# A change to a kernel

A Trainium2 kernel in raw Bass. Each change is traced through the code before it is run; then its result is given, and at the end why.

## The inputs

From the reference program:

~~~python
D_MODEL = 1024
BATCH = 1
SEQ = 256
DEPTH = 2
HEAD_DIM = 64
N_HEADS_A = 8
N_HEADS_B = 8
D_A = N_HEADS_A * HEAD_DIM
D_B = N_HEADS_B * HEAD_DIM
D_MIX = D_A + D_B
D_IN = 4 * D_A + 4 * D_B
SPLIT_POINTS = (D_A, 2 * D_A, 3 * D_A, 4 * D_A,
                4 * D_A + D_B, 4 * D_A + 2 * D_B, 4 * D_A + 3 * D_B)
DILATED_PATTERNS = ((128, 1), (512, 4), (2048, 16))
MOBA_BLOCK = 256
MOBA_TOPK = 3
MOBA_QCHUNK = 128
ROPE_THETA = 500000.0
ROPE_DIM = HEAD_DIM // 4
RMS_EPS = 1e-6
NEG_INF = -1e30
GRID_W = 64
CTX_LEN = 256
N_SUB = 3
D_FF = 2816
NA_HEADS = 8
NA_HEAD_DIM = 64
NA_KH = 8
NA_KW = 16
ML_HEADS = 4
ML_HEAD_DIM = 128
ML_CHUNK = 128
ROPE_THETA_2 = 10000.0
SG_CHUNK = 128
SG_WIDTH = 2048
SG_GROUPS = 8
NA_WIDTH = NA_HEADS * NA_HEAD_DIM
ML_WIDTH = ML_HEADS * ML_HEAD_DIM
MIX_WIDTH = NA_WIDTH + ML_WIDTH
N_GATES = 4 * ML_HEADS
P_EVEN = 3 * NA_WIDTH + 4 * ML_WIDTH + N_GATES
N_EVEN = (DEPTH + 1) // 2
N_ODD = DEPTH // 2
EPS = 1e-6
def setup_inputs(seed=0):
    out = dict(first_inputs(seed))
    for name, value in second_inputs(seed + 1).items():
        if name != "x":
            out[name + "_2"] = value
    return out
def setup_inputs(seed=0):
    import zlib
    import numpy as np
    out = dict(_drawn_inputs(seed))
    spreads = {}
    factors = {'pre_norm_gain': 3.022,
     'post_norm_gain': 3.651,
     'b_ada': 2.821,
     'b_mod_2': 2.726,
     'norm_g_2': 2.909,
     'na_rpb_2': 25.931,
     'ml_head_g_2': 22.818,
     'sg_ln_g_2': 8.0,
     'sg_ln_b_2': 41.68,
     'sg_b_s_2': 3.138}
    for name, (base, spread) in spreads.items():
        noise = np.random.default_rng([zlib.crc32(name.encode()), seed]).standard_normal(out[name].shape)
        drawn = base * np.exp(spread * noise) if base else spread * noise
        out[name] = jnp.asarray(drawn.astype(out[name].dtype))
    for name, factor in factors.items():
        out[name] = (out[name] * factor).astype(out[name].dtype)
    return out
~~~

## The kernel

This version passes the check below. Parts that the changes do not touch are left out, as marked.

~~~python
import itertools
from contextlib import ExitStack
import numpy as np
import concourse.bass as bass
from concourse import mybir
F32 = mybir.dt.float32
F32R = mybir.dt.float32r
I32 = mybir.dt.int32
ALU = mybir.AluOpType
ACT = mybir.ActivationFunctionType
AXX = mybir.AxisListType.X
D = 1024
# ... lines 13 to 17 left out
    out, at = {}, 0
# ... lines 19 to 22 left out
CO, NCONST = _offsets(CONST_COLS)
VO, NVEC = _offsets(VEC_COLS)
def shape_constants():
    c = np.zeros((128, NCONST), np.float32)
    def put(name, a):
        o, n = CO[name]
        c[:a.shape[0], o:o + n] = a.reshape(a.shape[0], n)
    put("ident", np.eye(128, dtype=np.float32))
    invf = np.power(np.float32(500000.0), -np.arange(0, 16, 2, dtype=np.float32) / np.float32(16)).astype(np.float32)
    put("invf", np.broadcast_to(invf, (128, 8)))
    fs = np.zeros((8, 2), np.float32)
    fs[0::2, 0] = 1.0
    fs[1::2, 1] = 1.0
    put("fsel", fs)
    put("sel", np.tile(np.eye(8, dtype=np.float32), (5, 1)) * (np.arange(40) // 8 % 4 == 0)[:, None])
    pos = np.arange(256)
    inv = np.power(np.float32(10000.0), -np.arange(32, dtype=np.float32) / np.float32(32)).astype(np.float32)
    ang = np.concatenate([(pos // 64).astype(np.float32)[:, None] * inv,
                          (pos % 64).astype(np.float32)[:, None] * inv], axis=1).astype(np.float32)
    for name, f in (("acos", np.cos), ("asin", np.sin)):
        put(name, f(ang.astype(np.float64)).astype(np.float32).reshape(2, 128, 64).transpose(1, 0, 2))
    col = np.arange(64)
    lo = np.clip(col - 8, 0, 48)
    inw = (col[None, :] >= lo[:, None]) & (col[None, :] < lo[:, None] + 16)
    put("ncm", np.tile(np.where(inw, 0.0, 8 * NEG).astype(np.float32), (2, 1)))
    t = np.arange(256)
    d = t[:, None] - t[None, :]
    count = (((d >= 0) & (d <= 128)).astype(np.int64) + ((d >= 0) & (d % 4 == 0)) + ((d >= 0) & (d % 16 == 0)))
    a = np.where(count > 0, 8 * np.log(np.maximum(count, 1)), 8 * NEG).astype(np.float32)
    b = np.where(d >= 0, 0.0, 8 * NEG).astype(np.float32)
    blk = np.concatenate([a[:128, :128], a[128:, :], b[:128, :128], b[128:, :]], axis=1)
# ... lines 54 to 60 stand in the diff
def weight_tiles():
    out = []
# ... lines 63 to 80 left out
        for kind, g in (("k", 1), ("v", 1), ("g", 0), ("g", 1)):
            rows("w_in", (l,), 0, 8, BASE1[kind] + g * 2048)
        for kc in (0, 4):
# ... lines 84 to 86 left out
    for kind in PROJ2:
        rows("mix_w_in_2", (0,), 0, 8, BASE2[kind])
    for kc in (4, 0):
# ... lines 90 to 99 left out
W_B1, W_F00, W_MX, W_F01, W_F10, W_SG, W_F11, W_ALL = (0, 40), 80, 146, 182, 248, 314, 362, 428
# ... lines 101 to 116 left out
    at = {}
# ... lines 118 to 120 left out
    for first, last, count, of in ((16, 33, 24, 26), (43, 70, 24, 24), (W_F00 + 8, W_MX - 10, 64, 64),
                                   (W_F01 + 4, W_F10 - 10, 32, 32), (W_F10 + 4, W_SG - 10, 24, 24), (W_SG + 5, W_SG + 26, 8, 8)):
# ... lines 123 to 128 left out
NHI, NHX, CTX_FROM, CTX_TO = 6, 2, 72, W_F01
NSLOT, NARENA, NCTX, NXC = 9, 7, 2, 2
def high_buffers():
    where, before, held = [], [], {}
    for n in range(W_ALL):
        free = [b for b in range(NHI + NHX + 1) if b < NHI or b < NHI + NHX and (n < CTX_FROM or n >= W_MX + 30)
# ... lines 135 to 140 left out
HB, HPREV = high_buffers()
def split_times(lead):
    ends = [40, 80, W_MX, W_F01, W_F10, W_SG, W_F11]
    last, n = [], lead
# ... lines 145 to 169 left out
def place_stream():
    kinds = ["base"] * NSLOT + ["arena"] * NARENA + ["ctx"] * NCTX + ["xc"] * NXC
    where, before, free, holder = {}, {}, [-2.0] * len(kinds), {}
# ... lines 173 to 178 left out
        free[s], holder[s] = r, item
    return where, before
ORDER = stream_order()
SLOT, PREV = place_stream()
class Signal:
    def __init__(self, name):
        self.name, self.sem, self.n, self.at, self.known = name, None, 0, {}, False
    def put(self, *what, by=1):
        self.n += by
        assert not self.known or self.at[what] == self.n, (self.name, what)
        assert self.known or what not in self.at, (self.name, what)
        self.at[what] = self.n
        return by
# ... lines 192 to 199 left out
class Engine:
    def __init__(self, e):
        self.e, self.seen = e, {}
    def wait_ge(self, signal, value):
        if value > self.seen.get(signal.name, 0):
            self.seen[signal.name] = value
            self.e.wait_ge(signal.sem, value)
    def mm(self, out, a, b, start, stop):
        return self.e.matmul(out, a, b, start=start, stop=stop)
    def tr(self, out, a, ident):
        return self.e.transpose(out, a, ident)
    def act(self, out, a, f, **kw):
        return self.e.activation(out, a, f, **kw)
    def tt(self, out, a, b, op):
        return self.e.tensor_tensor(out, a, b, op)
# ... lines 215 to 225 left out
    def cp(self, out, a):
        return self.e.tensor_copy(out, a)
# ... lines 228 to 230 left out
        return self.e.reduce_sum(out, a, axis=AXX)
    def memset(self, out, v):
        return self.e.memset(out, v)
    def dma(self, out, a):
        return self.e.dma_start(out, a)
class Bank:
    def __init__(self, ap):
        self.ap, self.till = ap, ()
    def free(self):
        return [(s, s.of(*what)) for s, *what in self.till]
# ... lines 241 to 247 left out
def build(nc, I, out):
    ctx = ExitStack()
    with ctx:
        SB0, SB1 = 16512, 229312
        ctx.enter_context(nc.sbuf_tensor("sb_all", [128, (SB1 - SB0) // 4], F32))
        place = [SB0]
        def sb(name, shape, dt=F32, at=None):
            n = (4 * int(np.prod(shape[1:])) + 31) // 32 * 32
            if at is None:
                at = place[0]
                place[0] += n
            assert at + n <= SB1, (name, at + n - SB1)
            return nc.alloc_sbuf_tensor_at("sb_" + name, shape, dt, offset=at)
        signals = []
        def signal(name):
            s = Signal(name)
            s.sem = ctx.enter_context(nc.semaphore(name))
            signals.append(s)
            return s
        banks2 = [ctx.enter_context(nc.psum_tensor(f"bank{i}", [128, 2, 512], F32)) for i in range(4)]
        bank = [Bank(banks2[i // 2][:, i % 2, :]) for i in range(8)]
        AB, TB, ALLB, HB3 = Ring(bank[:4]), Ring(bank[4:]), Ring(bank), Ring(bank[4:7])
        MS, MP = Ring(bank[4:6]), Ring(bank[6:])
        ring, ring_r = [], []
        def slot(at):
            n = len(ring)
            ring.append(sb(f"w{n}", [128, 2, 512], at=at))
            ring_r.append(sb(f"w{n}r", [128, 2, 512], F32R, at=at))
        for _ in range(NSLOT):
            slot(place[0])
            place[0] += 4096
# ... lines 279 to 284 stand in the diff
        hTh, hTl = hT[:, 0], hT[:, 1]
        HI_ = [sb(f"hi{i}", [128, 2, 512], F32R) for i in range(NHI)]
        HI_ += [sb(f"hi{NHI + i}", [128, 2, 512], F32R, at=ht_at + 8192 + i * 4096) for i in range(NHX)]
        cst = sb("cst", [128, NCONST])
        vec = sb("vec", [128, NVEC])
        rows3 = sb("rows3", [128, 3 * D])
        G = [rows3[:, i * D:(i + 1) * D] for i in range(3)]
        SG = [sb(f"sg{i}", [128, 512]) for i in range(4)]
        tm_at = place[0]
        TM = [sb(f"tm{i}", [128, 512]) for i in range(2)]
# ... lines 295 to 308 left out
        ang, kk = (sb(x, [128, 2, 2, 8]) for x in ("ang", "kk"))
# ... lines 310 to 319 left out
        def at_arena(name, off, shape, dt=F32):
            return sb(name, shape, dt, at=arena_at + 4 * off)
# ... lines 322 to 337 left out
        HI, LO, USED, ACC = signal("high_part"), signal("low_part"), signal("tile_used"), signal("product")
        TRP, SCO, PVS, GBC = signal("transposed"), signal("scores"), signal("weighted"), signal("gate_rows")
# ... lines 340 to 346 stand in the diff
            slot(arena_at + 4 * (5888 + i * 1024))
        for i in range(NCTX):
# ... lines 349 to 351 left out
        def release(item):
            return (USED, USED.of(item[1])) if item[0] == "w" else (MOD, MOD.of("tile", item[1]))
# ... lines 354 to 359 left out
        BANK, ENDED = {}, {}
        def ended(*key):
            s, *what = ENDED.get(key, (USED, -1))
            return s, s.of(*what)
        def done(s, *what):
            return s, s.of(*what)
        def sp_program(e):
            e.dma(crow[:, :], I["cvec"][0:1, :]).then_inc(LD["cb"].sem, LD["cb"].put(0, by=16))
            e.dma(X[:, :, :], I["x"].rearrange("(j p) d -> p j d", p=128)).then_inc(LD["x"].sem, LD["x"].put("x", by=16))
            e.dma(cst[:, 0:136], I["consts"][:, 0:136]).then_inc(LD["cst"].sem, LD["cst"].put(0, by=16))
# ... lines 370 to 375 left out
                    e.dma(cst[:, 136:], I["consts"][:, 136:]).then_inc(LD["cst2"].sem, LD["cst2"].put(0, by=16))
# ... lines 377 to 390 left out
        def act_tick(e, t, last=W_ALL - 1):
            while cursor["hi"] <= min(last, HSPLIT[t]):
                n = cursor["hi"]
                cursor["hi"] += 1
                e.wait_ge(*landed(("w", n)))
                if HB[n] == NHI + NHX:
                    e.wait_ge(*done(PVS, 1, 1, 7))
                if HPREV[n] >= 0:
                    e.wait_ge(*done(USED, HPREV[n]))
                e.act(HI_[HB[n]][:, :, :], ring[SLOT["w", n]][:, :, :], ACT.Copy).then_inc(HI.sem, HI.put(n))
        def dve_tick(e, t, last=W_ALL - 1, vectors=True):
# ... lines 402 to 473 left out
        gate_rows = nc.dram_tensor("gate_rows", (len(GROW), D), F32).ap()
# ... lines 475 to 516 left out
        def dve_normalize(e, s, p, src, after=(), halves=(0, 1)):
# ... lines 518 to 549 left out
        def turned_rows(s, p, c2, h=None):
# ... lines 551 to 579 left out
        def act_first_chunk(e):
            t, h, _ = turned_rows("a0", 0, 0)
# ... lines 582 to 599 left out
        def act_high(e, s, p, c2, hfree):
            t, h, _ = turned_rows(s, p, c2)
# ... lines 602 to 605 left out
        def dve_high(e, s, p, c2, hfree):
            t, h, _ = turned_rows(s, p, c2)
# ... lines 608 to 651 left out
        def rows_turned(s):
            return [done(TRP, "norm", s, p, 3) for p in parts_of(s)]
# ... lines 654 to 657 left out
        HPARTS = h_cols(hTh), h_cols(hTl)
        def pe_unit(e, t, key, parts, at, banks, which, ready, first, last, used=True, terms="hla"):
# ... lines 660 to 662 left out
            for x in which:
# ... lines 664 to 667 left out
                for k in range(2):
                    kc = at + k
# ... lines 670 to 697 left out
        def pe_transposes(e, key, src, c0, nch, ready, ring_, till, which=None):
            for c2 in range(nch // 2) if which is None else which:
                b = BANK[(*key, c2)] = ring_.take()
                for f in b.free():
                    e.wait_ge(*f)
                for f in ready:
                    e.wait_ge(*f)
                for h in range(2):
                    for j in range(2):
                        c = c0 + (c2 * 2 + h) * 128
                        m = e.tr(b.ap[:, h * 256 + j * 128:h * 256 + j * 128 + 128], src[:, j, c:c + 128], ident)
                m.then_inc(TRP.sem, TRP.put(*key, c2))
                b.till = till(c2)
        def pair(b):
            return (b.ap if isinstance(b, Bank) else b)[:, :].rearrange("p (a b) -> p a b", a=2)
        def act_split(e, key, dst, nch, after, which=None):
# ... lines 714 to 719 left out
        def dve_split(e, key, dst, nch, which=None):
# ... lines 721 to 727 left out
        blk = carve(0, 2, 384)
# ... lines 729 to 766 left out
        def pe_first_tiles(e):
# ... lines 768 to 770 left out
            for u, k in ((0, 0), (1, 0), (0, 1), (1, 1), (2, 0), (2, 1), (3, 0), (3, 1)):
                h, l, banks = HI_[HB[u]], ring_r[SLOT["w", u]], BANK[b1_banks(0, u)[0]]
# ... lines 773 to 1263 left out
                AE.sem, AE.put("cb", *((0,) if nh else (0, nh))))
# ... lines 1265 to 1267 left out
                e.act(CB[i][:, :], CB[i][:, :], ACT.Silu).then_inc(AE.sem, AE.put("cb", i))
# ... lines 1269 to 1310 left out
            e.dma(blk.rearrange("p a b -> p (a b)"), I["blk"][:, :]).then_inc(LD["blk"].sem, LD["blk"].put(0, by=16))
# ... lines 1312 to 1314 left out
                    LD["cb2"].sem, LD["cb2"].put(i, by=16))
# ... lines 1316 to 1338 left out
        def pe_up(e, t, key, banks, ns, lo, n, k0, ready, first, last, used, terms="hla"):
# ... lines 1340 to 1376 left out
        def pe_up_pair(e, t, key, banks, k0, ready):
            w, l = HI_[HB[t]], ring_r[SLOT["w", t]]
            last, ahead = k0 == 6, k0 in (2, 6)
            def wide(bi, k):
                kc, c = k0 + k, slice(bi * 128, bi * 128 + 128)
# ... lines 1382 to 1412 left out
            def f(kc, part, xs):
                s11, x = b0 + kc // 2, kc % 2 if ns == 2 else 0
                if s11 == 0:
                    return [done(AE if part == "h" else DE, "g" + part, s, 0, x)]
                return [done(AE if part == "h" and ns == 1 else DE, "g" + part, s, s11, x)]
# ... lines 1418 to 1420 left out
        def pe_ffn(e, s):
# ... lines 1422 to 1425 left out
            for i, (b0, b1) in enumerate(f["halves"]):
                for s11 in range(b0, b1):
                    key = ("u", s, s11)
                    if ns == 2:
                        banks = BANK[key] = [ALLB.take() for _ in range(4)]
                    else:
                        banks = BANK[key] = bank[0:2] if s11 == 0 else bank[4 * (s11 % 2):4 * (s11 % 2) + 4]
# ... lines 1433 to 1461 left out
                for nh in range(2):
                    key = ("d", s, b0, nh)
                    if ns == 2:
                        banks = BANK[key] = [ALLB.take() for _ in range(4)]
                    else:
                        banks = BANK[key] = bank[2:4] if nh else bank[6:8]
# ... lines 1468 to 1483 left out
        def pe_last_tiles(e, t0, key, parts, banks):
# ... lines 1485 to 1487 left out
            for half in range(2):
                c = slice(half * 256, half * 256 + 256)
                o = (bank[0] if half else banks[1]).ap[:, c]
                for k in range(7, 11):
# ... lines 1492 to 1496 left out
                    for x in range(2):
                        kc = 2 * k + x
# ... lines 1499 to 1767 left out
        def dve_end(e, residual):
# ... lines 1769 to 1777 left out
            e.tt(TM[1][:, :], BANK[key][1].ap[:, :], g[:, 512:1024], ALU.mult).then_inc(DE.sem, DE.put("last", 0))
            e.wait_ge(DE, DE.n)
            e.tt(X[:, 1, 512:1024], X[:, 1, 512:1024], TM[1][:, :], ALU.add).then_inc(RES.sem, RES.put("m12", 0, 1, "half", 0))
# ... lines 1781 to 1784 left out
            e.tt(sums_[:, 0:1], sums_[:, 0:1], hs[:, 0:1], ALU.add).then_inc(DE.sem, DE.put("last", "sum"))
            e.wait_ge(*ended(*key, 1))
            e.wait_ge(DE, DE.n)
            e.wait_ge(RES, RES.n)
            e.tt(TM[1][:, 256:512], bank[0].ap[:, 256:512], g[:, 768:1024], ALU.mult).then_inc(DE.sem, DE.put("last", 1))
            e.wait_ge(DE, DE.n)
            e.tt(X[:, 1, 768:1024], X[:, 1, 768:1024], TM[1][:, 256:512], ALU.add).then_inc(
                RES.sem, RES.put("m12", 0, 1, "half", 1))
# ... lines 1793 to 1796 left out
        def dve_context_tail(e):
            key = ("d", "m00", 6, 1)
# ... lines 1799 to 1807 stand in the diff
        r_a = carve(11264, 512)[0:8, :]
        NU = [carve(11776, 512), carve(12288, 512), carve(11264, 512)]
        gw, hg = carve(12288, 8, 16), carve(12800, 512)
# ... lines 1811 to 1816 stand in the diff
        r_i, r_f, r_b, r_c = (SG[i][0:8, :] for i in range(4))
        myT = [tuple(at_arena(f"myT{g}{x}", g * 8192 + i * 1024, [128, 4, 256], F32R) for i, x in enumerate("hl"))
# ... lines 1819 to 1836 stand in the diff
        MX[27].insert(1, ("o", 0))
        MX[27].append(("ml", (None, 6)))
# ... lines 1839 to 1849 stand in the diff
            o = u - 28
            return ("mo", o // 2 % 2), o % 2 * 2, o < 4 and o % 2 == 0, o >= 4 and o % 2 == 1
        def mx_evac(kind, j):
            if kind in ("mv", "nv"):
                return (DE if j % 2 else AE, "mx", kind, j)
            if kind == "o":
                return (AE, "mx", kind, j)
            return (DE if j >= 2 else AE, "mx", kind, j)
        def pe_mixer(e):
            pe_context_tail(e)
            AB.i = HB3.i = 0
            for u in range(32):
                key, at, first, last = mx_tile(u)
                if u < 28:
                    kind = PROJ2[u // 4]
                    n = NQ[kind]
                    parts, ready = HPARTS, hT_ready("m01", "cx1")
                else:
                    n = 2
                    parts, ready = [cols_of(t) for t in myT[1]], split_ready("y", "mx", 1)
                if first:
# ... lines 1871 to 1881 stand in the diff
                    elif what == "gates":
                        pe_gates(e)
# ... lines 1884 to 1893 stand in the diff
                            e.wait_ge(*f)
                        e.wait_ge(*done(DE, "r_b"))
                        for j in range(2):
                            m = e.tr(b.ap[:, j * 8:j * 8 + 8], r_b[:, j * 128:(j + 1) * 128], ident[0:8, 0:8])
                        m.then_inc(TRP.sem, TRP.put("pf"))
                        b.till = ((DE, "fcol"),)
                    elif what == "ml":
# ... lines 1901 to 1903 left out
            for j in range(2):
                for u in range(32, 36) if j else (32, 34, 33, 35):
                    key, at, first, last = mx_tile(u)
                    if j == 1 and u == 35:
                        pe_norm(e, "m02")
                    pe_unit(e, W_MX + u, key, [cols_of(t) for t in myT[0]], at, BANK[key], (j,), split_ready("y", "mx", 0),
# ... lines 1910 to 1915 stand in the diff
                e.wait_ge(*f)
            e.wait_ge(*done(DE, "gw", 3))
            for x, s in enumerate(("m01", "cx1")):
# ... lines 1919 to 1926 left out
            m.then_inc(ACC.sem, ACC.put("gates"))
            b.till = ((AE, "r_f"), (AE, "r_i"))
        def act_gates(e):
            pg = BANK["gates"].ap
            e.wait_ge(*done(ACC, "gates"))
# ... lines 1932 to 1934 left out
            e.act(r_f, pg[64:72, :], ACT.Copy).then_inc(AE.sem, AE.put("r_f"))
# ... lines 1936 to 1940 left out
                e.act(r_a, r_f, ACT.Abs, bias=gb1).then_inc(AE.sem, AE.put("gs", 0))
                e.wait_ge(AE, AE.n)
                e.act(r_a, r_a, ACT.Exp, scale=-1.0).then_inc(AE.sem, AE.put("gs", 1))
                e.wait_ge(AE, AE.n)
                e.act(r_a, r_a, ACT.Ln, bias=1.0).then_inc(AE.sem, AE.put("gs", 2))
            if i == 2:
                e.wait_ge(*done(DE, "gs_a"))
                e.act(PGr[0:8, :], r_a, ACT.Copy).then_inc(AE.sem, AE.put("gs", 3))
                e.act(r_s[32:40, :], r_a, ACT.Copy).then_inc(AE.sem, AE.put("gs", 4))
        def dve_gate_sums(e, i):
# ... lines 1951 to 1957 left out
            if i == 0:
                e.wait_ge(*done(AE, "gs", 0))
                step(e.ts(r_f, r_f, gb1, 0.0, ALU.add, ALU.min), "gs_f")
            elif i == 1:
                e.wait_ge(*done(AE, "gs", 2))
# ... lines 1963 to 1966 left out
            else:
# ... lines 1968 to 1970 left out
                step(e.stt(r_b, r_c, C("fsel")[0:8, 1:2], r_b, ALU.mult, ALU.add), "r_b")
                e.wait_ge(*done(AE, "r_i"))
                step(e.tt(r_a, r_i, r_b, ALU.subtract), "gs_a")
                e.wait_ge(*done(AE, "gs", 4))
                e.tt(r_s[0:8, :], r_a, PGr[0:8, :].bitcast(F32), ALU.subtract).then_inc(DE.sem, DE.put("A"))
# ... lines 1976 to 1982 stand in the diff
                        for f in b.free():
                            e.wait_ge(*f)
                        e.mm(b.ap[:, :], mqT[:, h, j * 128:(j + 1) * 128], mkT[:, h, :], True, True).then_inc(
                            SCO.sem, SCO.put("ml", h, j))
                        b.till = ((DE, "mp", h, 2 + j),)
                    for d in range(2):
# ... lines 1989 to 1993 left out
                        e.wait_ge(*done(AE, "gs", 4))
                        e.mm(b.ap[:, :], sel_r[:, r:r + 1].to_broadcast([40, 128]), r_s[:, :], True, True).then_inc(
                            SCO.sem, SCO.put("mA", h, d))
# ... lines 1997 to 2005 left out
                        m.then_inc(TRP.sem, TRP.put("ml", h, j))
# ... lines 2007 to 2018 left out
                        m.then_inc(PVS.sem, PVS.put("ml", h, j))
# ... lines 2020 to 2028 left out
                        e.act(SG[c][:, :], SG[c][:, :], ACT.Exp, bias=q[:, 4 + c:5 + c]).then_inc(EX.sem, EX.put("ml", h, c))
                    e.wait_ge(*done(DE, "mf", h))
                    e.act(q[:, 12:16], q[:, 12:16], ACT.Exp).then_inc(EX.sem, EX.put("ml", h, 4))
# ... lines 2032 to 2053 left out
        def dve_mlstm(e, i):
            for h, ph in (i,):
                if h is not None:
                    q = st_[:, h, :]
                    mx, nm, den, fl_, rn = (q[:, n * 4:n * 4 + 4] for n in range(5))
# ... lines 2059 to 2079 left out
                    e.tt(mx, mx, nm, ALU.max).then_inc(DE.sem, DE.put("mm", h))
# ... lines 2081 to 2125 left out
        def na_step(i):
            return i // 4 * 2 + i % 2, i // 2 % 2
# ... lines 2128 to 2136 left out
            if v in (5, 9):
                pe_neighbour_spread(e, v // 4 - 1)
# ... lines 2139 to 2145 stand in the diff
                    h, j = na_step(i)
                    pr, po = h // 2, 64 * (h % 2)
                    q = (nqh, nqh, nql)[x][po:po + 64, pr, j * 128:(j + 1) * 128]
                    k = nkl[pr // 2][po:po + 64, pr % 2, :] if x == 1 else nkh[po:po + 64, pr, :]
                    m = e.mm(BANK["nS", i].ap[:, :], q, k, x == 0, x == 2)
                    if x == 2:
                        m.then_inc(SCO.sem, SCO.put("na", i))
# ... lines 2153 to 2202 left out
        def act_neighbour_turn(e, n):
            h, j = na_step(n)
            e.wait_ge(*done(TRP, "na", n))
# ... lines 2206 to 2212 stand in the diff
        def act_neighbour_repeat(e, g):
            e.wait_ge(*done(DE, "na_recip", g))
# ... lines 2215 to 2218 left out
            e.act(SG[3].rearrange("p (j h d) -> p j h d", j=2, h=4), na_shares(g).unsqueeze(3).to_broadcast([128, 2, 4, 64]),
                  ACT.Copy).then_inc(AE.sem, AE.put("na_recip", g))
        def act_neighbour_spread(e, g):
            e.wait_ge(*done(TRP, "nR", g))
            e.act(y[:, g, 0:512], BANK["nR", g].ap[:, :], ACT.Copy).then_inc(AE.sem, AE.put("nR", g))
# ... lines 2224 to 2270 left out
        def act_mixer(e):
            for u in range(33):
# ... lines 2273 to 2276 left out
                key, at, first, last = mx_tile(u)
                if last and u < 28:
                    act_projected_mixer(e, PROJ2[u // 4])
                for what, i in MX.get(u, ()):
                    if what == "cx":
                        act_norm(e, "cx1", 0, [], i)
                    elif what == "gates":
                        act_gates(e)
                    elif what == "gs":
                        act_gate_sums(e, i)
                    elif what == "nqs":
# ... lines 2288 to 2299 stand in the diff
                        e.act(TDST[kind][:, 0:2, half * 128:half * 128 + 256], pair(BANK["t", kind, half, 0]), ACT.Copy).then_inc(
                            AE.sem, AE.put("t", kind, half, 0))
                        act_tick(e, W_MX + u)
                    elif what == "ml":
# ... lines 2304 to 2306 left out
                    elif what == "y":
                        e.wait_ge(*done(SCO, "na", 15))
                        e.wait_ge(*done(DE, "O", "na", i))
                        e.act(myT[0][0][:, 2 * i:2 * i + 2, :], neighbour_rows(i), ACT.Copy).then_inc(
                            AE.sem, AE.put("y", "mx", 0, i))
                if u == 0:
                    for nh in range(2):
                        if nh == 1:
                            act_tick(e, W_MX + 1)
                        for j in range(2):
# ... lines 2317 to 2322 stand in the diff
                    continue
                b = BANK["mx", kind][j].ap
                e.wait_ge(*ended("mx", kind, j))
                if kind in ("mv", "nv"):
                    e.wait_ge(*done(ACC, "gates"))
                    e.act((mv if kind == "mv" else nv)[:, j, :], b[:, :], ACT.Copy).then_inc(AE.sem, AE.put(*what))
                elif kind == "o":
                    e.act(sig[:, j, :], b[:, :], ACT.Tanh, scale=0.5).then_inc(AE.sem, AE.put(*what))
                else:
                    for f in tq_free(kind, 0):
                        e.wait_ge(*f)
# ... lines 2334 to 2344 stand in the diff
                    e.wait_ge(*done(DE, "mg", j))
                    e.stt(y[:, j, 512:1024], sig[:, j, :], 1.0, y[:, j, 512:1024], ALU.add, ALU.mult).then_inc(
# ... lines 2347 to 2349 left out
                b = BANK["mx", kind][j].ap
                e.wait_ge(*ended("mx", kind, j))
# ... lines 2352 to 2367 stand in the diff
                e.wait_ge(*done(*mx_evac(kind, j)))
                e.wait_ge(DE, DE.n)
                for n, (a, b) in enumerate(((x1, co), (x2, si), (x1, si), (x2, co))):
                    e.tt(w4[n], a, b, ALU.mult).then_inc(DE.sem, DE.put("ax", kind, j, n))
                e.wait_ge(DE, DE.n)
                e.tt(x1, w4[0], w4[1], ALU.subtract).then_inc(DE.sem, DE.put("axial", kind, 2 * j))
                e.tt(x2, w4[2], w4[3], ALU.add).then_inc(DE.sem, DE.put("axial", kind, 2 * j + 1))
        def dve_mixer(e):
            dve_tick(e, W_MX + 1, vectors=False)
            dve_context_tail(e)
            for u in range(33):
# ... lines 2379 to 2381 left out
                key, at, first, last = mx_tile(u)
                if last and u < 27:
                    dve_projected_mixer(e, PROJ2[u // 4])
                for what, i in MX.get(u, ()):
# ... lines 2386 to 2391 left out
                    elif what == "gs":
                        dve_gate_sums(e, i)
                    elif what == "nb":
                        dve_neighbour_bias(e, 0)
                        dve_neighbour_bias(e, 1)
# ... lines 2397 to 2411 stand in the diff
                        e.cp(TDST[kind][:, 2:4, half * 128:half * 128 + 256], pair(BANK["t", kind, half, 1])).then_inc(
                            DE.sem, DE.put("t", kind, half, 1))
                    elif what == "o":
                        dve_projected_mixer(e, "o")
                    elif what == "pf":
                        e.wait_ge(*done(TRP, "pf"))
                        e.cp(fcol, BANK["pf"].ap[:, 0:16]).then_inc(DE.sem, DE.put("fcol"))
# ... lines 2419 to 2422 left out
                    elif what == "y":
                        c = slice(2 * i, 2 * i + 2)
                        e.wait_ge(*done(AE, "y", "mx", 0, i))
                        e.tt(myT[0][1][:, c, :], neighbour_rows(i), myT[0][0][:, c, :].bitcast(F32), ALU.subtract).then_inc(
                            DE.sem, DE.put("y", "mx", 0, i))
# ... lines 2428 to 2438 left out
        def dve_gate_weights(e):
# ... lines 2440 to 2442 left out
            e.wait_ge(*done(LD["small"], 1))
            e.ts(hg, hg, 0.5, None, ALU.mult).then_inc(DE.sem, DE.put("half_gain"))
            for t in range(2):
# ... lines 2446 to 2448 left out
                e.cp(gwh[c], gsrc).then_inc(DE.sem, DE.put("gw", 2 * t))
                e.wait_ge(DE, DE.n)
                e.tt(gwl[c], gsrc, gwh[c].bitcast(F32), ALU.subtract).then_inc(DE.sem, DE.put("gw", 2 * t + 1))
        def gw_free():
            return [done(USED, W_MX - 1)]
        def pool_mixer(e):
            e.wait_ge(*done(USED, W_MX - 1))
            e.dma(gw, I["gw"].rearrange("p (k n) -> p k n", k=8)).then_inc(LD["small"].sem, LD["small"].put("gw", by=16))
            e.dma(hg, I["ml_head_g"].partition_broadcast(128)).then_inc(LD["small"].sem, LD["small"].put(1, by=16))
# ... lines 2458 to 2461 left out
            pool_rstd(e, "cx1")
            pool_norm(e, "cx1")
            for f in rows_turned("cx1"):
# ... lines 2465 to 2470 stand in the diff
                    e.memset(rows3[:, 768:1024], 0.0).then_inc(PO.sem, PO.put("zeros", 0))
                    e.wait_ge(*done(RES, 1, 1, 1))
                    e.memset(rows3[:, 1792:2048], 0.0).then_inc(PO.sem, PO.put("zeros"))
                if h == 4:
                    e.wait_ge(*done(AE, "mh", 3, 1))
                    e.ts(hr[:, :], hs[:, :], 1.0 / 128, 1e-6, ALU.mult, ALU.add).then_inc(PO.sem, PO.put("hr0"))
# ... lines 2477 to 2480 left out
                for ph in range(2):
                    s = LD[f"nb{h % 4}"]
                    e.dma(nb[h % 4][ph * 64:ph * 64 + 64, :], I["na_rpb"][:, h, (1 - ph) * 64:(7 - ph) * 64]).then_inc(
                        s.sem, s.put(*((h,) if ph else (h, 0)), by=16))
# ... lines 2485 to 2496 left out
        def pe_spatial(e):
            AB.i = 0
            for u in range(44):
                key, at, first, last = sg_tile(u)
                if first:
                    BANK[key] = [AB.take() for _ in range(2)]
                parts, ready = (HPARTS, hT_ready("m11")) if u < 32 else ([cols_of(t) for t in umT], split_ready("um"))
# ... lines 2504 to 2516 left out
            for j in range(2):
                for u in range(44, 48):
                    key, at, first, last = sg_tile(u)
# ... lines 2520 to 2539 left out
        def act_spatial(e):
            for u in range(45):
                act_tick(e, W_SG + u)
                key, at, first, last = sg_tile(u)
# ... lines 2544 to 2687 left out
def kernel(**a):
# ... lines 2689 to 2693 left out
    def put(name, v):
        o, n = VO[name]
        vecs[:v.shape[0], o:o + n] = v
    bias = np.concatenate([a["b_ada"].reshape(2, 3, 1024), a["b_mod_2"].reshape(6, 3, 1024)])
    spread = lambda v: v.reshape(-1, 128, 8).transpose(1, 0, 2).reshape(128, -1)
    for i, kind in enumerate(("sh", "sc", "gt")):
        put("b" + kind, (spread if kind == "gt" else cols)(bias[:, i]))
    put("gain", cols(np.concatenate([a["pre_norm_gain"], a["norm_g_2"].reshape(6, 1024)])))
# ... lines 2702 to 2708 stand in the diff
            for stages, ms in ((("a0",), a["w_ada"][:1]), (("a1",), a["w_ada"][1:]),
                               (("m00", "m01", "m02"), a["w_mod_2"][:1]), (("m10", "m11", "m12"), a["w_mod_2"][1:]))
            for m in ms for j, s in enumerate(stages) for i, k in enumerate(("sh", "sc", "gt"))}
    mw = np.stack([(wide[name][:, c::8] if name[-2:] == "gt" else wide[name][:, c * 128:(c + 1) * 128]).T
                   for name, c, _ in MT])
    rpb = np.pad(a["na_rpb_2"][0][:, 4:11, :], ((0, 0), (0, 0), (48, 48)))
# ... lines 2715 to 2721 stand in the diff
        final_g=a["final_g_2"],
    )
    nc = bacc.Bacc("TRN2", target_bir_lowering=False, num_devices=1)
    ins, feed = {}, {}
    for k, v in arrays.items():
        v = np.ascontiguousarray(v)
# ... lines 2728 to 2733 left out
~~~

## The check

Each version is built for the chip and then run in the instruction-level simulator with its race detector on. The run must end, and the outputs must be finite and agree with the reference within bounds. A version can fail by a data race, a semaphore race, a deadlock, NaN or inf, wrong values, a read of memory that it has not written, or a refusal by the build. The simulator fills memory that was never written with NaN and refuses most reads of bytes that still belong to an earlier tile.

## Change 1, to the kernel above

~~~diff
--- before.py
+++ after.py
@@ -54,7 +54,9 @@
     f = np.where(d >= 0, 0.0, NEG).astype(np.float32)
     r = np.where(d <= 0, 0.0, NEG).astype(np.float32)
     mlm = np.concatenate([f[:128], f[128:], r[:128], r[128:]], axis=1)
-    return c, np.ascontiguousarray(blk), np.ascontiguousarray(mlm)
+    turn = [np.concatenate([f(ang.astype(np.float64)).T, sign * f(ang.astype(np.float64)).T]).astype(np.float32)
+            for f, sign in ((np.cos, 1), (np.sin, -1))]
+    return c, np.ascontiguousarray(blk), np.ascontiguousarray(mlm), np.ascontiguousarray(np.concatenate(turn, axis=1))
 BASE1 = dict(q=0, k=512, v=1024, g=1536)
 BASE2 = dict(nq=0, nk=512, nv=1024, mq=1536, mk=2048, mv=2560, o=3072)
 PROJ2 = ("nq", "mq", "mk", "mv", "nk", "nv", "o")
@@ -279,6 +281,7 @@
         X = sb("X", [128, 2, D])
         xc_at = place[0]
         XC = sb("XC", [128, 2, D])
+        xn_at = place[0]
         XN = sb("XN", [128, 2, D])
         ht_at = place[0]
         hT = sb("hT", [128, 2, 2, 8, 256], F32R)
@@ -340,7 +343,7 @@
         AE, EX, SQ = signal("act_out"), signal("exp"), signal("squares")
         DE, SMX, RES, MOD = signal("dve_out"), signal("masked"), signal("residual"), signal("modulation")
         PO = signal("pool_out")
-        LD = {k: signal("load_" + k) for k in ("cb", "cb2", "cst", "cst2", "vec", "x", "pos", "xc", "blk", "small", "mlm", "nb0", "nb1", "nb2", "nb3",
+        LD = {k: signal("load_" + k) for k in ("cb", "cb2", "cst", "cst2", "vec", "x", "pos", "xc", "blk", "small", "mlm", "axt", "nb0", "nb1", "nb2", "nb3",
                                                 "sg", "fg", "out", "row", "g0", "g1", "g2")}
         slot_load = [signal(f"slot{i}") for i in range(NSLOT + NARENA + NCTX + NXC)]
         for i in range(NARENA):
@@ -1799,9 +1802,9 @@
             dve_residual(e, XC, G[0], "x00", BANK[key][2:4], [ended(*key, 2 + j) for j in range(2)], 1,
                          ("dm", "m00", 6, 1, 1), ("ctx", 6))
         nqT, nv = carve(0, 4, 256), carve(3072, 4, 512)
-        nqh, nql = at_arena("nqh", 5120, [128, 4, 256], F32R), at_arena("nql", 6144, [128, 4, 256], F32R)
+        nqh, nql = at_arena("nqh", 5120, [128, 4, 256], F32R), at_arena("nql", 0, [128, 4, 256], F32R)
         nkh = at_arena("nkh", 1024, [128, 4, 512], F32R)
-        nkl = [at_arena(f"nkl{i}", (7168, 0)[i], [128, 2, 512], F32R) for i in range(2)]
+        nkl = [sb("nkl0", [128, 2, D], F32R, at=xn_at)[:, :, 0:512], at_arena("nkl1", 6144, [128, 2, 512], F32R)]
         mqT, mkT, mv = carve(5120, 4, 256), carve(6144, 4, 512), carve(8192, 4, 512)
         sig = carve(10240, 2, 512)
         r_s = at_arena("r_s", 11264, [40, 512], F32R)
@@ -1811,6 +1814,7 @@
         gwh, gwl = (at_arena(f"gw{x}", 3072 + i * 576, [128, 8, 72], F32R) for i, x in enumerate("hl"))
         nb = [G[i // 2][:, i % 2 * 384:i % 2 * 384 + 384] for i in range(4)]
         xcf = XC[:, :, :].rearrange("p a b -> p (a b)")
+        turn_cos, turn_sin = xcf[:, 0:256], xcf[:, 256:512]
         mlm = xcf[:, 1024:2048].rearrange("p (a b) -> p a b", a=4)
         NP = [xcf[:, i * 1024:(i + 1) * 1024].rearrange("p (j x c) -> p j x c", j=2, x=4) for i in range(2)]
         TQ = [xcf[:, 0:1024].rearrange("p (a b) -> p a b", a=2), XN[:, :, 0:512]]
@@ -1819,18 +1823,17 @@
                for g in range(2)]
         NQ = {"mq": 2, "mk": 4, "mv": 4, "nk": 4, "nq": 2, "nv": 4, "o": 2}
         MXB = {kind: W_MX + 4 * i for i, kind in enumerate(PROJ2)}
-        TURN = {"mq": [(0, 1)], "mk": [(0, 1), (2, 0)], "nk": [(0, 1), (2, 0)], "nq": [(0, 0)]}
-        TDST = {"nq": nqT, "mq": mqT, "mk": mkT}
+        TURN = {"mq": [(0, 1)], "nq": [(0, 0)]}
+        TDST = {"nq": nqT, "mq": mqT}
         MX = {5: [("cx", (0, 1))], 6: [("cx", (2, 3))], 7: [("t", ("nq", 0))], 8: [("gates", 0)],
-              9: [("gs", 0)], 10: [("t", ("mq", 0)), ("gs", 1)], 11: [("gs", 2)], 12: [("t", ("mk", 2)), ("t", ("mk", 0))],
-              13: [("pf", 0)]}
+              9: [("gs", 0)], 10: [("t", ("mq", 0)), ("gs", 1)], 11: [("gs", 2)], 13: [("pf", 0)]}
         for h in range(4):
             for u, ph in ((13, 0), (13, 1), (14, 2), (15, 3)):
                 MX.setdefault(u + 2 * h, []).insert(0 if ph == 3 else 9, ("ml", (h, ph)))
         for h in range(4):
             MX.setdefault(16 + 2 * h, []).append(("ml", (h, 4)))
         MX[20] += [("nqs", 0)]
-        MX[21] += [("t", ("nk", 0)), ("t", ("nk", 2)), ("nb", 0)]
+        MX[21] += [("nb", 0)]
         for v, u in enumerate((22, 23, 24, 25, 26, 27, 27, 28, 30, 31)):
             MX.setdefault(u, []).append(("na", v))
         MX[25].append(("ml", (None, 5)))
@@ -1839,11 +1842,9 @@
         MX.setdefault(29, []).append(("y", 0))
         MX[31] += [("y", 1)]
         def turned(kind, half):
-            if kind == "nk":
-                return [done(s, "t", kind, half, c2) for s in (AE, DE) for c2 in range(2)]
             return [done(AE, "t", kind, half, 0), done(DE, "t", kind, half, 1)]
-        def all_turned(kind):
-            return [f for half, _ in TURN[kind] for f in turned(kind, half)]
+        def keys_turned(kind, f):
+            return [done(AE, "keys", kind, f), done(DE, "keys", kind, f)]
         def mx_tile(u):
             if u < 28:
                 return ("mx", PROJ2[u // 4]), u % 4 * 2, u % 4 == 0, u % 4 == 3
@@ -1871,11 +1872,14 @@
                     BANK[key] = [AB.take() for _ in range(n)]
                 if u == 0:
                     pe_head(e, "m01", W_MX, key, BANK[key])
+                elif key[1] in ("mk", "nk"):
+                    pe_keys(e, W_MX + u, key, at, BANK[key], ready, first, last)
                 elif u >= 4:
                     pe_unit(e, W_MX + u, key, parts, at, BANK[key], range(n), ready, first, last)
                 if last:
                     for j in range(n):
-                        BANK[key][j].till = (mx_evac(kind, j),)
+                        BANK[key][j].till = ((DE if kind == "nk" else AE, "keys", kind, j),) if kind in ("mk", "nk") else (
+                            mx_evac(kind, j),)
                 for what, i in MX.get(u, ()):
                     if what == "cx":
                         pe_norm(e, "cx1", 0, i)
@@ -1884,10 +1888,10 @@
                     elif what == "t":
                         kind, half = i
                         buf = TQ[dict(TURN[kind])[half]]
-                        w = [done(DE, "axial", kind, 3)] if kind[0] == "m" and half == 0 else \
+                        w = [done(DE, "axial", kind, 3)] if kind == "mq" else \
                             [done(*mx_evac(kind, half)), done(*mx_evac(kind, half + 1))]
-                        pe_transposes(e, ("t", kind, half), buf, 0, 4, w, TB if kind != "nk" else MP if half else MS,
-                                      lambda c2, i=i: ((DE if c2 or i[0] == "nk" else AE, "t", *i, c2),))
+                        pe_transposes(e, ("t", kind, half), buf, 0, 4, w, TB,
+                                      lambda c2, i=i: ((DE if c2 else AE, "t", *i, c2),))
                     elif what == "pf":
                         b = BANK["pf"] = TB.take()
                         for f in b.free():
@@ -1910,6 +1914,30 @@
                             first, last, used=j == 1)
                 for nh in range(2):
                     BANK["mo", nh][j].till = ((DE, "dm", "mx", nh, j),)
+        def pe_keys(e, t, key, at, banks, ready, first, last):
+            h, l = HI_[HB[t]], ring_r[SLOT["w", t]]
+            e.wait_ge(*done(HI, t))
+            e.wait_ge(*done(LO, t))
+            for f in range(4):
+                c = slice(f * 128, f * 128 + 128)
+                if first:
+                    for w in banks[f].free():
+                        e.wait_ge(*w)
+                for k in range(2):
+                    kc = at + k
+                    for w in ready(kc, "h", range(4)) + ready(kc, "l", range(4)):
+                        e.wait_ge(*w)
+                    o = pair(banks[f])
+                    e.mm(o, h[:, k, c], hTh[:, :, kc, :], first and k == 0, False)
+                    e.mm(o, l[:, k, c], hTh[:, :, kc, :], False, False)
+                    m = e.mm(o, h[:, k, c], hTl[:, :, kc, :], False, last and k == 1)
+                if f == 3:
+                    m.then_inc(USED.sem, USED.put(t))
+                    if last:
+                        ENDED[(*key, f)] = (USED, t)
+                elif last:
+                    m.then_inc(ACC.sem, ACC.put(*key, f))
+                    ENDED[(*key, f)] = (ACC, *key, f)
         def pe_gates(e):
             b = BANK["gates"] = TB.take()
             for f in b.free():
@@ -1976,7 +2004,7 @@
         def pe_mlstm(e, i):
             for h, ph in (i,):
                 if ph == 0:
-                    for f in all_turned("mq") + all_turned("mk"):
+                    for f in turned("mq", 0) + keys_turned("mk", h):
                         e.wait_ge(*f)
                     for j in range(2):
                         b = BANK["mS", h, j] = MS.take()
@@ -2139,7 +2167,7 @@
         def pe_neighbour_scores(e, *steps):
             for i in steps:
                 b = BANK["nS", i] = HB3.take()
-                for f in b.free() + [done(AE, "nqs"), done(DE, "nqs")] + all_turned("nk"):
+                for f in b.free() + [done(AE, "nqs"), done(DE, "nqs")] + keys_turned("nk", na_step(i)[0] // 2):
                     e.wait_ge(*f)
             for x in range(3):
                 for i in steps:
@@ -2206,7 +2234,7 @@
             if h >= 2:
                 e.wait_ge(*done(PVS, "na", h // 2 - 1))
             else:
-                e.wait_ge(*done(TRP, "t", "nk", 2, 1))
+                e.wait_ge(*done(DE, "keys", "mk", 3))
                 e.wait_ge(*done(DE, "mU", 3, 3))
             e.act(NP[h % 2][:, j, :, :], BANK["nP", n].ap.rearrange("p (x c) -> p x c", x=4), ACT.Copy).then_inc(
                 AE.sem, AE.put("nPT", n))
@@ -2288,12 +2316,6 @@
                         for f in turned("nq", 0) + [done(SCO, "ml", 3, 1)]:
                             e.wait_ge(*f)
                         e.act(nqh[:, :, :], nqT, ACT.Copy).then_inc(AE.sem, AE.put("nqs"))
-                    elif what == "t" and i[0] == "nk":
-                        for c2 in range(2):
-                            e.wait_ge(*done(TRP, "t", *i, c2))
-                            e.act(nkh[:, c2 * 2:c2 * 2 + 2, i[1] * 128:i[1] * 128 + 256], pair(BANK["t", *i, c2]),
-                                  ACT.Copy).then_inc(AE.sem, AE.put("t", *i, c2))
-                        act_tick(e, W_MX + u)
                     elif what == "t":
                         kind, half = i
                         e.wait_ge(*done(TRP, "t", kind, half, 0))
@@ -2317,6 +2339,12 @@
                             square(e, "cx1", XC, j, nh, SQ, [done(RES, "ctx", 6, j, nh), *rows_turned("m01")])
             act_edge(e, "m02", W_MX + 32, ("mx",), (0, 1), [done(DE, "y", "mx", 0, 1)], hT_free("m02"))
         def act_projected_mixer(e, kind):
+            for f in range(4) if kind in ("mk", "nk") else ():
+                b = BANK["mx", kind][f].ap
+                e.wait_ge(*ended("mx", kind, f))
+                e.act((mkT if kind == "mk" else nkh)[:, f, :], b[:, :], ACT.Copy).then_inc(AE.sem, AE.put("keys", kind, f))
+            if kind in ("mk", "nk"):
+                return
             for j in range(NQ[kind]):
                 s, *what = mx_evac(kind, j)
                 if s is not AE:
@@ -2334,11 +2362,13 @@
                     e.act(TQ[dict(TURN[kind])[0]][:, j, :], b[:, :], ACT.Copy).then_inc(AE.sem, AE.put(*what))
         def tq_free(kind, half):
             return {("nq", 0): lambda: [*rows_turned("m01"), done(DE, "xn", "cx1", 1, 1)],
-                    ("mq", 0): lambda: rows_turned("cx1"),
-                    ("mk", 0): lambda: [done(TRP, "t", "mq", 0, 1)], ("mk", 2): lambda: [done(TRP, "t", "nq", 0, 1)],
-                    ("nk", 0): lambda: [done(TRP, "t", "mk", 0, 1)], ("nk", 2): lambda: [done(TRP, "t", "mk", 2, 1)]}[kind, half]()
+                    ("mq", 0): lambda: rows_turned("cx1")}[kind, half]()
         def dve_projected_mixer(e, kind):
-            for j in range(NQ[kind]):
+            if kind == "mk":
+                dve_memory_keys(e)
+            if kind == "nk":
+                dve_neighbour_keys(e)
+            for j in range(NQ[kind]) if kind not in ("mk", "nk") else ():
                 s, *what = mx_evac(kind, j)
                 if kind == "o":
                     e.wait_ge(*done(s, *what))
@@ -2352,16 +2382,29 @@
                 if kind in ("mv", "nv"):
                     e.wait_ge(*done(ACC, "gates"))
                     e.cp((mv if kind == "mv" else nv)[:, j, :], b[:, :]).then_inc(DE.sem, DE.put(*what))
-                else:
-                    for f in tq_free(kind, 2):
-                        e.wait_ge(*f)
-                    e.cp(TQ[dict(TURN[kind])[2]][:, j - 2, :], b[:, :]).then_inc(DE.sem, DE.put(*what))
-            if kind in ("mq", "mk"):
+            if kind == "mq":
                 dve_axial(e, kind)
+        def dve_memory_keys(e):
+            e.wait_ge(*done(LD["axt"], 0))
+            for f in range(4):
+                b, z = mkT[:, f, 0:256], TM[f % 2]
+                e.wait_ge(*done(AE, "keys", "mk", f))
+                e.tt(z[64:128, 0:256], b[0:64, :], turn_sin[0:64, :], ALU.mult).then_inc(DE.sem, DE.put("kx", f, 0))
+                e.tt(z[0:64, 0:256], b[64:128, :], turn_sin[64:128, :], ALU.mult).then_inc(DE.sem, DE.put("kx", f, 1))
+                e.wait_ge(DE, DE.n)
+                e.tt(b, b, turn_cos, ALU.mult).then_inc(DE.sem, DE.put("kx", f, 2))
+                e.wait_ge(DE, DE.n)
+                e.tt(b, b, z[:, 0:256], ALU.add).then_inc(DE.sem, DE.put("keys", "mk", f))
+        def dve_neighbour_keys(e):
+            for f in range(4):
+                e.wait_ge(*done(AE, "keys", "nk", f))
+                e.wait_ge(*done(SCO, "ml", 1, 1))
+                e.tt(nkl[f // 2][:, f % 2, :], BANK["mx", "nk"][f].ap[:, :], nkh[:, f, :].bitcast(F32), ALU.subtract).then_inc(
+                    DE.sem, DE.put("keys", "nk", f))
         def dve_axial(e, kind):
-            v = TQ[dict(TURN[kind])[0]].rearrange("p j (h d t) -> p j h d t", h=4, t=2)
+            v = TQ[dict(TURN[kind])[0]].rearrange("p j (h t d) -> p j h t d", h=4, t=2)
             for j in range(2):
-                x1, x2 = v[:, j, :, :, 0], v[:, j, :, :, 1]
+                x1, x2 = v[:, j, :, 0, :], v[:, j, :, 1, :]
                 co = C("acos")[:, j * 64:(j + 1) * 64].unsqueeze(1).to_broadcast([128, 4, 64])
                 si = C("asin")[:, j * 64:(j + 1) * 64].unsqueeze(1).to_broadcast([128, 4, 64])
                 w4 = [TM[i // 2][:, i % 2 * 256:i % 2 * 256 + 256].rearrange("p (h d) -> p h d", h=4) for i in range(4)]
@@ -2397,15 +2440,6 @@
                     elif what == "nqs":
                         e.wait_ge(*done(AE, "nqs"))
                         e.tt(nql[:, :, :], nqT, nqh[:, :, :].bitcast(F32), ALU.subtract).then_inc(DE.sem, DE.put("nqs"))
-                    elif what == "t" and i[0] == "nk":
-                        e.wait_ge(*done(SCO, "ml", 3, 1))
-                        for c2 in range(2):
-                            c = (slice(None), slice(c2 * 2, c2 * 2 + 2), slice(i[1] * 128, i[1] * 128 + 256))
-                            e.wait_ge(*done(AE, "t", *i, c2))
-                            if c2:
-                                e.wait_ge(*done(DE, "nqs"))
-                            e.tt(nkl[c2][:, :, c[2]], pair(BANK["t", *i, c2]), nkh[c].bitcast(F32), ALU.subtract).then_inc(
-                                DE.sem, DE.put("t", *i, c2))
                     elif what == "t":
                         kind, half = i
                         e.wait_ge(*done(TRP, "t", kind, half, 1))
@@ -2465,6 +2499,8 @@
                 e.wait_ge(*f)
             e.wait_ge(*done(DE, "xn", "cx1", 1, 1))
             e.dma(mlm.rearrange("p a b -> p (a b)"), I["mlm"][:, :]).then_inc(LD["mlm"].sem, LD["mlm"].put(0, by=16))
+            e.wait_ge(*done(TRP, "t", "nq", 0, 1))
+            e.dma(xcf[:, 0:512], I["axt"][:, :]).then_inc(LD["axt"].sem, LD["axt"].put(0, by=16))
             for h in range(8):
                 if h == 0:
                     e.wait_ge(*done(RES, "ctx", 6, 1, 1))
@@ -2702,7 +2738,10 @@
     put("post", spread(a["post_norm_gain"]))
     put("bs", a["sg_b_s_2"][0].T)
     put("gb", a["ml_gate_b_2"].reshape(8, 2))
-    consts, blk, mlm = shape_constants()
+    consts, blk, mlm, axt = shape_constants()
+    by_halves = a["mix_w_in_2"].copy()
+    by_halves[..., 1536:2560] = by_halves[..., 1536:2560].reshape(1, 1024, 8, 64, 2).swapaxes(-1, -2).reshape(1, 1024, 1024)
+    a["mix_w_in_2"] = by_halves
     w = np.stack([np.concatenate([a[name][ix][r:r + 256, n:n + 512 // len(ns)] for n in ns], axis=1)
                   .reshape(2, 128, 512).transpose(1, 0, 2).reshape(128, 1024) for name, ix, r, ns in weight_tiles()])
     wide = {s + k: m[:, (3 * j + i) * 1024:(3 * j + i + 1) * 1024]
@@ -2715,7 +2754,7 @@
     rpb = np.stack([rpb[:, :, 63 - c:127 - c] for c in range(64)])
     arrays = dict(
         x=a["x"][0], ctx=a["ctx_2"][0], positions=a["positions"].reshape(2, 128).T, vecs=vecs, consts=consts, blk=blk,
-        mlm=mlm, cvec=np.concatenate([a["c"], a["c_2"], a["c_ctx_2"][None]]), w=w, mw=mw,
+        mlm=mlm, axt=axt, cvec=np.concatenate([a["c"], a["c_2"], a["c_ctx_2"][None]]), w=w, mw=mw,
         gw=a["mix_w_in_2"][0][:, 3584:3600].reshape(8, 128, 16).transpose(1, 0, 2).reshape(128, 128),
         na_rpb=rpb.reshape(64, 8, 448), ml_head_g=a["ml_head_g_2"].reshape(512),
         sg_ln_g=a["sg_ln_g_2"][0], sg_ln_b=a["sg_ln_b_2"][0], sg_w_s=a["sg_w_s_2"][0].transpose(2, 0, 1),
~~~

### Trace

**Step 1. The hunks.**
- `shape_constants`: returns a fourth array, cos and signed sin with features on rows.
- `xn_at`: records XN's address.
- `LD`: one more semaphore, `load_axt`.
- `nql` moves to arena 0; `nkl0` goes on XN[:,:,0:512], `nkl1` to arena 6144.
- `turn_cos`, `turn_sin`: views of xcf 0:256 and 256:512.
- `TURN`, `TDST`, `MX`: the mk and nk transposes go.
- `keys_turned` replaces `all_turned`.
- `pe_mixer`, `pe_keys`: mk and nk come out as features by tokens, banks AB 0–3, signals ACC and USED.
- `pe_mlstm`, `pe_neighbour_scores`, `act_neighbour_turn`: changed waits.
- ACT and DVE: turn branches for nk removed; key copies, `dve_memory_keys`, `dve_neighbour_keys` added; `dve_axial` pairs by halves.
- Pool: one more DMA into xcf 0:512.
- Host: mq and mk weight columns permuted; `axt` passed.

**Step 2. The table and the permutation.** `ang` is 256 by 64, so each `turn` entry is [128, 256] and `axt` is [128, 512], equal to `xcf[:, 0:512]`. Rows 0–63 of sin are positive, rows 64–127 negative. `by_halves[..., 1536:2560]` reshapes 1024 columns as 8 heads × 64 × 2 and swaps the last two; column 2d goes to d and 2d+1 to 64+d. The range is exactly mq (1536) and mk (2048). Queries use `"p j (h t d)"`, the same order, so dot products are unchanged. The gates columns 3584:3600 are outside it. Whether `a` holds numpy arrays (needed for the item assignment) is decided in lines 2689–2693, left out.

**Step 3. `pe_keys` arithmetic.** For u=8, `at`=0, f=0: lhsT is `h[:, k, 0:128]`, rhs `hTh[:, :, kc, :]`, [128, 2, 256], output `pair(banks[f])`, [128, 2, 256]: 512 fp32, one bank. Three products per k: hh, lh, hl. Start is set only for k=0 of u=8. Could one start clear another partial sum? Each f has its own bank; the Trainium skill confines the clearing to one bank. At u=11, `at`=6, kc is 6 and 7, so all eight chunks are summed. Stream 0 is m01, as `enumerate(("m01", "cx1"))` in `pe_gates` has it, so columns 0:256 are x tokens and get the rotation; before, `axial` also touched only j 0 and 1.

**Step 4. Its signals.** At u=11, f=0..2 put ACC ("mx","mk",f) and f=3 puts USED(11+W_MX). The last matmul of the tile is f=3, k=1, after every read of `HI_` and the ring slot; matmuls complete in program order by the Trainium skill's TensorE page. ACT waits on `ended("mx", kind, f)`, which finds each. Bank reuse: mk gets `(AE, "keys", "mk", j)`, since only ACT reads it; nk gets `(DE, "keys", "nk", j)`, and DVE's read follows ACT's through `done(AE, "keys", "nk", f)`. No two engines meet in a bank.

**Step 5. `dve_memory_keys`.** f=0: z=TM[0]. First op: inputs b[0:64], sin[0:64], output z[64:128] = x1·sin. Second: inputs at 64, output z[0:64] = −x2·sin. Both SBUF inputs share a start quadrant, so the Vector hang rule is not touched. `e.wait_ge(DE, DE.n)` precedes b·cos in place, and another precedes b+z. Results x1cos−x2sin and x2cos+x1sin are right. f=2 rewrites TM[0], last read by "keys" of f=0; the wait in f=1 covers that. Is TM[0] still being read by the mq rotation at f=0? The transposes at u=10 wait on ("axial","mq",3), PE then issues u=11, and ACT's copy follows it: closed.

**Step 6. The table's memory.** xcf 0:512 lies in TQ[0], holding nq rows. Pool waits `done(TRP, "t", "nq", 0, 1)` first; c2=0 was issued earlier on PE. DVE waits `done(LD["axt"], 0)`, a full 16 on its own semaphore. Next writer: NP[0] by `act_neighbour_turn`, which now waits `done(DE, "keys", "mk", 3)`, after the last table read. Could Pool's wait block? It has already waited on cx1's turned rows, at PE u=6; u=7 needs only nq's evacuation, which needs "xn","cx1", done by then. No cycle.

**Step 7. `nql` over `nqT`.** Arena 0..1024 is exactly `nqT`, so the subtract works in place, same address per element. ACT's read of `nqT` is done, by `e.wait_ge(*done(AE, "nqs"))`. Next writer `myT[0][0]` waits `done(SCO, "na", 15)`, the last reader of `nql`.

**Step 8. `nkl1` over mkT heads 0 and 1.** 6144..7168 is the first half of mkT. DVE writes after `done(SCO, "ml", 1, 1)`, and heads 0 and 1, once rotated, are read only by those scores. PE issues them at u=15; DVE waits at u=19, while PE's u=20 waits for DVE's result. That order has no cycle.

**Step 9. `nkl0` on XN.** Before, XN[:,:,0:512] held nk rows until u=21; now it stays alive through the scores. The mq transposes that read it precede the ml scores on PE, so the write is ordered. Who overwrites it later? The m02 normalisation depends on y, hence on `done(SCO, "na", 15)`. If `y` shared XN (its definition is left out), would `y[:, g, 0:512]` destroy keys? `nkl[0]` serves pr 0 and 1, heads 0–3, `na_step` 0..7; spread g=0 needs shares of those heads, hence follows their scores, and heads 4–7 read `nkl[1]`. Columns 512:1024 are disjoint.

**Step 10. `nkh` and mkT written earlier.** `nkh` at 1024..3072 is now written at u=19, not 21. The printed neighbours (nqT to 1024, gwh and nv from 3072) do not overlap. mkT is written at u=11 rather than 12; Pool's `gw` DMA into the arena after USED of W_MX−1 suggests that its bytes are free by then.

**Step 11. Removed blocks.** mk took four banks of TB (ring of four), nk two each of MS and MP (rings of two), so later rotation is unchanged and each bank's `till` still guards it. Scores wait `keys_turned("mk", h)` and `keys_turned("nk", h//2)`, each on both engines, matching the slice they read. The dropped `act_tick` calls share the `cursor`; the loop's own call is left out. No printed line still asks for ("t","mk"), ("t","nk") or ("axial","mk").

**Step 12. Weighing.** No printed line yields a fault. The riskiest access is `nkl0` on XN during the neighbour scores, closed by `na_step` giving it only heads 0–3 and by `done(SCO, "na", 15)`; what remains is in unseen lines. The forecast is a pass.

Verdict before the run: it passes the check (chance of passing: 82 in 100).

### Result

The version passed the check. It also gave the right result on a Trainium2 chip.

## Why change 1 passed

A near version failed with a data race:

~~~text
PsumBankConflict: PSUM bank conflict (core 0): DVE READ(bank0) and the earlier Activation READ(bank0) both use PSUM bank 0, partitions 0-31, and nothing orders them: the earlier instruction is Activation instruction #474 and engine DVE is only synchronized with Activation instructions through #472.
Prior Instruction I-10365 : ACT Activation wait:S[product]>=69 out=[dt.float32@sb_arena_115_set+6400:[[13520, 128], [1, 256]]] in=[dt.float32@bank0_set+256:[[1024, 128], [1, 256]], 0, 1, 0] func=ActivationFunctionType.Copy  update:S[act_out]++1
[cut]
~~~

From that version to this one:

~~~diff
--- before.py
+++ after.py
@@ -1879,5 +1879,5 @@
                 if last:
                     for j in range(n):
-                        BANK[key][j].till = ((AE, "keys", kind, j), (DE, "keys", kind, j)) if kind in ("mk", "nk") else (
+                        BANK[key][j].till = ((DE if kind == "nk" else AE, "keys", kind, j),) if kind in ("mk", "nk") else (
                             mx_evac(kind, j),)
                 for what, i in MX.get(u, ()):
@@ -2343,8 +2343,5 @@
                 b = BANK["mx", kind][f].ap
                 e.wait_ge(*ended("mx", kind, f))
-                if kind == "mk":
-                    e.act(mkT[:, f, 256:512], b[:, 256:512], ACT.Copy).then_inc(AE.sem, AE.put("keys", kind, f))
-                else:
-                    e.act(nkh[:, f, :], b[:, :], ACT.Copy).then_inc(AE.sem, AE.put("keys", kind, f))
+                e.act((mkT if kind == "mk" else nkh)[:, f, :], b[:, :], ACT.Copy).then_inc(AE.sem, AE.put("keys", kind, f))
             if kind in ("mk", "nk"):
                 return
@@ -2391,11 +2388,12 @@
             e.wait_ge(*done(LD["axt"], 0))
             for f in range(4):
-                b, z = BANK["mx", "mk"][f].ap, TM[f % 2]
-                e.wait_ge(*ended("mx", "mk", f))
-                e.tt(z[64:128, 0:256], b[0:64, 0:256], turn_sin[0:64, :], ALU.mult).then_inc(DE.sem, DE.put("kx", f, 0))
-                e.tt(z[0:64, 0:256], b[64:128, 0:256], turn_sin[64:128, :], ALU.mult).then_inc(DE.sem, DE.put("kx", f, 1))
-                e.tt(mkT[:, f, 0:256], b[:, 0:256], turn_cos, ALU.mult).then_inc(DE.sem, DE.put("kx", f, 2))
+                b, z = mkT[:, f, 0:256], TM[f % 2]
+                e.wait_ge(*done(AE, "keys", "mk", f))
+                e.tt(z[64:128, 0:256], b[0:64, :], turn_sin[0:64, :], ALU.mult).then_inc(DE.sem, DE.put("kx", f, 0))
+                e.tt(z[0:64, 0:256], b[64:128, :], turn_sin[64:128, :], ALU.mult).then_inc(DE.sem, DE.put("kx", f, 1))
                 e.wait_ge(DE, DE.n)
-                e.tt(mkT[:, f, 0:256], mkT[:, f, 0:256], z[:, 0:256], ALU.add).then_inc(DE.sem, DE.put("keys", "mk", f))
+                e.tt(b, b, turn_cos, ALU.mult).then_inc(DE.sem, DE.put("kx", f, 2))
+                e.wait_ge(DE, DE.n)
+                e.tt(b, b, z[:, 0:256], ALU.add).then_inc(DE.sem, DE.put("keys", "mk", f))
         def dve_neighbour_keys(e):
             for f in range(4):
~~~

The easiest place to break was bank sharing. `pe_keys` puts key feature block `f` of both streams into one bank, but only the first stream's columns are rotated, which invites ACT and DVE to take half a bank each.

The near version did that. ACT copied `b[:, 256:512]` into `mkT`, while DVE, waiting on the table load and `ended("mx", "mk", f)` but not on that copy, read `b[0:64, 0:256]` from the same bank. Both waited for the same product and not for each other. The message's ACT instruction reads `bank0_set+256` and writes `sb_arena_115_set+6400`, which is 6144+256, so it is the copy for `f`=0. The DVE read on partitions 0-31 is likely the first multiply by `turn_sin`.

The deciding rule is in the message and on the Trainium skill's PSUM page: two engines on one bank and quadrant collide, reads and disjoint columns included.

Here ACT alone reads an mk bank, through `e.act((mkT if kind == "mk" else nkh)[:, f, :], b[:, :], ACT.Copy)`. DVE takes `mkT[:, f, 0:256]` from SBUF after `done(AE, "keys", "mk", f)`, and the mk `till` names AE alone. For nk both engines do read the bank, but DVE waits `done(AE, "keys", "nk", f)` first, and `till` names the later reader.

The trace in hindsight. The forecast was right. Step 4 decided it: only ACT reads an mk bank, and DVE's read of an nk bank follows ACT's copy through the `keys` wait. Step 2 left the array type to unprinted lines; step 9 argued without `y`'s definition, and step 10 inferred from the `gw` DMA that the bytes under `mkT` were free one tile earlier. The pass settles these three for the simulator; the chip run settles the array type and the right result there.

To carry over. When a change lets two engines evacuate different columns of one PSUM bank, check for a wait between their reads: a shared wait on the producing matmul does not order them, and disjoint columns still collide.
